# A change to a kernel

A Trainium2 kernel in raw Bass. Each change is traced through the code before it is run; then its result is given, and at the end why.

## The inputs

From the reference program:

~~~python
D_MODEL = 1024
BATCH = 1
SEQ = 512
DEPTH = 1
NSA_HEADS = 16
NSA_KV_GROUPS = 2
NSA_HEADS_PER_GROUP = NSA_HEADS // NSA_KV_GROUPS
NSA_HEAD_DIM = 64
CMP_BLOCK = 32
CMP_STRIDE = 16
CMP_HIDDEN = 256
SLC_BLOCK = 64
SLC_TOPN = 16
WINDOW = 512
Q_BLOCK = 128
ROPE_THETA = 500000.0
ROPE_DIM = NSA_HEAD_DIM // 4
FORCED_SCORE = 1.0e4
RET_HEADS = 8
RET_KEY_DIM = 64
RET_VAL_DIM = 128
RET_CHUNK = 128
RET_ROPE_THETA = 10000.0
D_FF = 2816
EPS = 1e-6
GN_EPS = 1e-5
NEG_INF = -1e30
NSA_Q_W = NSA_HEADS * NSA_HEAD_DIM
NSA_KV_W = NSA_KV_GROUPS * NSA_HEAD_DIM
NSA_GATE_W = 3 * NSA_HEADS
RET_QK_W = RET_HEADS * RET_KEY_DIM
RET_V_W = RET_HEADS * RET_VAL_DIM
IN_WIDTHS = (NSA_Q_W, NSA_KV_W, NSA_KV_W, NSA_KV_W, NSA_KV_W, NSA_KV_W, NSA_KV_W,
             NSA_GATE_W, RET_QK_W, RET_QK_W, RET_V_W, RET_V_W, 2 * D_MODEL)
D_IN = sum(IN_WIDTHS)
CHUNK = 64
D_MIX = D_MODEL
DIFF_HEADS = 4
DIFF_QK_DIM = 64
DIFF_V_DIM = 2 * DIFF_QK_DIM
DIFF_WIDTH = DIFF_HEADS * DIFF_V_DIM
def setup_inputs(seed=0):
    out = dict(first_inputs(seed))
    for name, value in second_inputs(seed + 1).items():
        if name != "x":
            out[name + "_2"] = value
    return out
def setup_inputs(seed=0):
    import zlib
    import numpy as np
    out = dict(_drawn_inputs(seed))
    spreads = {}
    factors = {'ffn1_norm': 5.458,
     'mix_norm': 4.074,
     'cmp_pos_emb': 3.727,
     'ret_gn_gain': 8.0,
     'ffn2_norm': 7.522,
     'final_norm': 2.933,
     'rel_bias_2': 3.162,
     'ada_b_2': 4.879,
     'norm_g_2': 3.673,
     'diff_q_norm_2': 8.0,
     'diff_k_norm_2': 8.0,
     'diff_lambda_2': 5.944,
     'diff_sub_norm_2': 4.576,
     'mla_q_a_norm_2': 8.0,
     'mla_kv_a_norm_2': 8.0,
     'w_uq_2': 3.551,
     'w_uk_2': 3.914,
     'mla_q_norm_2': 8.0,
     'mla_k_norm_2': 8.0}
    for name, (base, spread) in spreads.items():
        noise = np.random.default_rng([zlib.crc32(name.encode()), seed]).standard_normal(out[name].shape)
        drawn = base * np.exp(spread * noise) if base else spread * noise
        out[name] = __import__('jax').numpy.asarray(drawn.astype(out[name].dtype))
    for name, factor in factors.items():
        out[name] = (out[name] * factor).astype(out[name].dtype)
    return out
~~~

## The kernel

This version passes the check below. Parts that the changes do not touch are left out, as marked.

~~~python
from contextlib import ExitStack
import math
import numpy as np
import concourse.bass as bass
from concourse import mybir
F32 = mybir.dt.float32
F32R = mybir.dt.float32r
BF16 = mybir.dt.bfloat16
I32 = mybir.dt.int32
ALU = mybir.AluOpType
ACT = mybir.ActivationFunctionType
AX = mybir.AxisListType.X
P = 128
S = 512
D = 1024
KD = D // P
NT = S // P
# ... lines 18 to 24 left out
GROUPS = 2
# ... lines 26 to 81 left out
        seen = np.zeros((P, NCP), np.float32)
# ... lines 83 to 97 left out
def build(nc, A, out):
    ctx = ExitStack()
    with ctx:
        ctx.enter_context(nc.allow_non_contiguous_dma(reason="short vectors of one number a feature"))
        names = {}
        def sem(name):
            if name not in names:
                names[name] = ctx.enter_context(nc.semaphore(name))
            return names[name]
        base = [16512]
        def at(name, shape, dt, offset=None):
            size = int(np.prod(shape[1:])) * 4
            if offset is None:
                offset = base[0]
                base[0] += (size + 31) // 32 * 32
            assert offset + size <= 229344, (name, offset + size)
            return nc.alloc_sbuf_tensor_at(name, shape, dt, offset=offset)
        cst = at("cst", [P, C_END], F32)
        col = at("col", [P, G_END], F32)
        mstat = at("mstat", [P, 2, 16], F32)
        x = at("x", [P, KD, S], F32)
        h_hi = at("h_hi", [P, KD, S], F32R)
        h_lo = at("h_lo", [P, KD, S], F32R)
        xg = at("xg", [P, KD, S], F32, base[0] - KD * S * 4)
        w_raw = [at(f"w_raw{i}", [P, 2048], F32) for i in range(2)]
        w_hi = [at(f"w_hi{i}", [P, 2048], F32R) for i in range(2)]
        w_lo = [at(f"w_lo{i}", [P, 2048], F32R) for i in range(2)]
        ARENA = base[0]
        KB = 1024
        u_hi = at("u_hi", [P, HALF_F, S], F32R, ARENA)
        u_lo = at("u_lo", [P, HALF_F, S], F32R, ARENA + 22 * KB)
        silu = [at(f"silu{i}", [P, S], F32, ARENA + (44 + 2 * i) * KB) for i in range(2)]
        act_f = at("act_f", [P, S], F32, ARENA + 48 * KB)
        ada_sum = at("ada_sum", [P, 3 * D], F32, ARENA + 50 * KB)
        ada_w = [at(f"ada_w{i}", [P, 3 * D // 2], F32, ARENA + 62 * KB + i * 6 * KB) for i in range(3)]
        sq = [at(f"sq{i}", [P, S], F32, ARENA + (84 + 2 * i) * KB) for i in range(2)]
        std = at("std", [P, S], F32, ARENA + 88 * KB)
        sq_w = [at(f"sq_w{i}", [P, S], F32, ARENA + (50 + 2 * i) * KB) for i in range(2)]
        sqsum_w = at("sqsum_w", [P, S], F32, ARENA + 54 * KB)
        std_w = at("std_w", [P, S], F32, ARENA + 56 * KB)
        rsx = at("rsx", [P, S], F32, ARENA + 96 * KB)
        rs = std
        tmp = at("tmp", [P, S], F32, ARENA + 92 * KB)
        tmp2 = at("tmp2", [P, S], F32, ARENA + 94 * KB)
        sqsum = at("sqsum", [P, S], F32, ARENA + 80 * KB)
        swapped = [at(f"swapped{i}", [P, S], F32, ARENA + kb * KB) for i, kb in enumerate((94, 27, 90, 32))]
        sqg = [at(f"sqg{i}", [P, S], F32, ARENA + (60 + 2 * i) * KB) for i in range(2)]
        sqgsum = at("sqgsum", [P, S], F32, ARENA + 64 * KB)
        rsf = at("rsf", [P, S], F32, ARENA + 78 * KB)
        xin = at("xin", [P, NT, D], F32, ARENA)
        xsq = at("xsq", [P, D], F32, ARENA + 84 * KB)
        xstat = at("xstat", [P, 3, NT], F32, ARENA + 98 * KB + 32)
        vrow = at("vrow", [N_VEC, P], F32, ARENA + 16 * KB)
        a_hi = at("a_hi", [P, KD, S], F32R, ARENA)
        a_lo = at("a_lo", [P, KD, S], F32R, ARENA + 16 * KB)
        N0 = ARENA + 32 * KB
        qT = at("qT", [P, KD, S], F32, N0)
        kv_c = at("kv_c", [P, 2, S], F32, N0 + 16 * KB)
        kv_s = at("kv_s", [P, 2, S], F32, N0 + 20 * KB)
        kz = at("kz", [P, 2, GROUPS, S], F32, N0 + 24 * KB)
        mask = at("mask", [P, S], F32, N0 + 32 * KB)
        vtok = at("vtok", [P, NT, 256], F32, N0 + 40 * KB)
        gates = at("gates", [P, NT, 48], F32, N0 + 44 * KB)
        T3 = at("T3", [P, 2, 16, NROW], F32, ARENA)
        w1 = at("w1", [P, 16, 256], F32, ARENA + 8 * KB + 256)
        w1v = [at(f"w1v{i}", [P, n, 256], F32, o) for i, (n, o) in enumerate(((8, ARENA + 84 * KB), (4, ARENA + 80 * KB), (4, N0 + 34 * KB)))]
        hid = at("hid", [P, 256], F32, ARENA + 25 * KB)
        posT = at("posT", [P, 2, 16], F32, ARENA + 25 * KB)
        pos_tok = at("pos_tok", [16, P], F32, ARENA + 26 * KB + 64)
        gl = [at(f"gl{i}", [P, 256], F32, ARENA + (27 + i) * KB) for i in range(2)]
        hidT = at("hidT", [P, 2, 2, GROUPS, NCP], F32, ARENA + 29 * KB)
        w2 = at("w2", [P, 2, 2, 128], F32, ARENA + 30 * KB)
        hrep = at("hrep", [P, 2, GROUPS, 4, NCP], F32, N0 + 20 * KB)
        kcz = at("kcz", [P, 2, GROUPS, NCP], F32, N0 + 45 * KB)
        kcr = at("kcr", [P, GROUPS, NCP], F32, N0 + 45 * KB + 512)
        vcz = at("vcz", [P, 4, GROUPS, DH], F32, ARENA + 78 * KB)
        pTc = at("pTc", [P, NT, 4, P], F32, N0 + 16 * KB)
        sc = [at(f"sc{i}", [P, HEADS, NCP], F32, N0 + (34 + 2 * i) * KB) for i in range(2)]
        sstat = at("sstat", [P, 3, HEADS], F32, N0 + 38 * KB)
# ... lines 177 to 182 stand in the diff
        dec = [at(f"dec{i}", [P, S], F32, N0 + (40 + 2 * i) * KB)[:, :] for i in range(2)] + [cst[:, C_COSN:C_COSN + S], cst[:, C_SINN:C_SINN + S]]
        rS = [at(f"rS{i}", [P, S], F32, N0 + (44, 46, 36, 38)[i] * KB) for i in range(4)]
        rsum = at("rsum", [P, NT, 4], F32, ARENA + 98 * KB)
        rstd = at("rstd", [P, S], F32, N0 + 38 * KB)
        rinv = at("rinv", [P, S], F32, N0 + 44 * KB)
        ro = at("ro", [P, RH, S], F32, ARENA + 80 * KB)
        r_hi = at("r_hi", [P, KD, S], F32R, N0)
        r_lo = at("r_lo", [P, KD, S], F32R, N0 + 16 * KB)
        rout = at("rout", [P, S], F32, N0 + 36 * KB)
        rsil = [at(f"rsil{i}", [P, S], F32, N0 + (32, 34, 40, 42)[i] * KB) for i in range(4)]
        m_hi = at("m_hi", [P, KD, S], F32R, ARENA + 64 * KB)
        m_lo = at("m_lo", [P, KD, S], F32R, ARENA + 80 * KB)
        sg = [cst[:, C_COSN:C_COSN + S], cst[:, C_SINN:C_SINN + S]]
        mixed, mt = cst[:, C_COSR:C_COSR + S], cst[:, C_SINR:C_SINR + S]
        ang = [at(f"ang{i}", [P, S], F32, ARENA + (50 + 2 * i) * KB) for i in range(4)]
        posi = at("posi", [P, S], I32, ARENA + 58 * KB)
        poci = at("poci", [P, NT], I32, ARENA + 76 * KB)
        rbt = at("rbt", [32, 4], F32, ARENA + 76 * KB + 64)
        sc_f = at("sc_f", [P, KD], F32, ARENA + 82 * KB)
        lamt = at("lamt", [P, 8], F32, ARENA + 76 * KB + 192)
        step = [at(f"step{i}", [P, S], BF16, ARENA + (16 + i) * KB) for i in range(STEPS)]
        bout = [at(f"bout{i}", [P, S], F32, ARENA + (28 + 2 * i) * KB) for i in range(2)]
        EARLY = 16
        first_step = [at(f"first_step{i}", [P, S], BF16, ARENA + (66 + i if i < 6 else 42 + i) * KB) for i in range(EARLY)]
        step_of = lambda i: first_step[i] if i < EARLY else step[(i - EARLY) % STEPS]
        hn = [tmp, tmp2, sqg[0], sqg[1]]
        thr = at("thr", [P, P], F32, ARENA + 72 * KB)
        dcol = at("dcol", [P, 4], F32, ARENA + 72 * KB + 512)
        dsig = at("dsig", [P, 4], F32, ARENA + 72 * KB + 544)
        wf = at("wf", [P, 48], F32, ARENA + 73 * KB)
        wsig = at("wsig", [P, 48], F32, ARENA + 73 * KB + 512)
        step_w = [at(f"step_w{i}", [P, 48], BF16, ARENA + 74 * KB + 512 + 192 * i) for i in range(6)]
        step_r = at("step_r", [P, 48], F32, ARENA + 74 * KB + 512 + 192 * 6)
        tsig = at("tsig", [P, P], F32, ARENA + 74 * KB)
        nsq = [at(f"nsq{i}", [P, S], F32, ARENA + (80 + 2 * i) * KB) for i in range(4)]
        rs_rows = [at("rs_rows0", [P, S], F32R, 16512 + 4 * C_SWAP), at("rs_rows1", [P, S], F32R, ARENA + 90 * KB)]
        pick = at("pick", [P, 64], F32R, 16512 + 4 * C_PERM)
        pick_wide = at("pick_wide", [P, 2, 4, 64], F32R, ARENA + 68 * KB)
        cosM, sinM = cst[:, C_COSN:C_COSN + S], cst[:, C_SINN:C_SINN + S]
        posb, pen = cst[:, C_COSR:C_COSR + S], cst[:, C_SINR:C_SINR + S]
        lim = col[:, G_MISC:G_MISC + NT]
        neglam = col[:, G_LAM:G_LAM + 1]
        dq = at("dq", [P, 4, S], F32, ARENA)
        dk = at("dk", [P, 4, S], F32, ARENA + 8 * KB)
        dv = at("dv", [P, NT, 512], F32, ARENA + 32 * KB)
        cqt = at("cqt", [P, 2, S], F32, ARENA + 40 * KB)
        ckr = at("ckr", [P, 2, S], F32, ARENA + 44 * KB)
        c_hi = at("c_hi", [P, 3, S], F32R, ARENA + 48 * KB)
        c_lo = at("c_lo", [P, 3, S], F32R, ARENA + 54 * KB)
        qm = at("qm", [P, 6, S], F32, ARENA + 60 * KB)
        kn = at("kn", [P, 4, S], F32, ARENA + 72 * KB)
        vm = at("vm", [P, NT, 512], F32, ARENA + 16 * KB)
        hidden = [pen] + [at(f"hidden{i}", [P, S], F32, ARENA + (52 + 2 * i) * KB)[:, :] for i in range(2)] + [posb]
        bias = at("bias", [P, NT, S], F32, ARENA + 40 * KB)
        latent2 = at("latent2", [P, 2, S], F32, ARENA + 56 * KB)
        latent_out = [cosM, sinM, latent2[:, 0, :], latent2[:, 1, :]]
        diff = at("diff", [P, 4, S], F32, ARENA + 72 * KB)
        diff_out = [diff[:, i, :] for i in range(4)]
        gate_out = [at(f"gate_out{i}", [P, S], F32, ARENA + (60 + 2 * i) * KB) for i in range(2)]
        z_hi = at("z_hi", [P, KD, S], F32R, ARENA + 16 * KB)
# ... lines 243 to 250 left out
        bank = [ctx.enter_context(nc.psum_tensor(f"bank{i}", [P, S], F32)) for i in range(4)]
# ... lines 252 to 257 left out
        first_slab, first_acc = {}, {}
# ... lines 259 to 261 left out
        def stage(name, items, accs):
            first_slab[name] = len(slabs)
            first_acc[name] = n_acc[0]
# ... lines 265 to 291 left out
        stage("rqk", [cols_slab(wi, (c, c + 256)) for c in range(W_RQ, W_RV, 256)], 8)
# ... lines 293 to 331 left out
        for i, name in enumerate(names_in_order):
            s1 = first_slab[names_in_order[i + 1]] if i + 1 < len(names_in_order) else len(slabs)
            a1 = first_acc[names_in_order[i + 1]] if i + 1 < len(names_in_order) else n_acc[0]
            ns = s1 - first_slab[name]
            acc_after += [first_acc[name] + (a1 - first_acc[name]) // ns * (j + 1) for j in range(ns)]
# ... lines 337 to 345 left out
        acc_full, acc_free = sem("acc_full"), sem("acc_free")
# ... lines 347 to 362 left out
        pair_units = lambda hp, ts: [(hp, t, br) for t in ts for br in range(2)]
        second = pair_units(1, (3, 0, 2, 1))
        UNITS = pair_units(0, range(NT))
# ... lines 366 to 371 left out
        for hp in range(2, 8):
            UNITS += [(hp, OUTER, 0), (hp, 3, 0), (hp, 1, BOTH), (hp, 3, 1), (hp, OUTER, 1)]
        def parts_of(u):
            hp, t, br = UNITS[u]
            tiles = [(0, br), (2, br)] if t == OUTER else [(t, 0), (t, 1)] if br == BOTH else [(t, br)]
            parts, at_col = [], 0
            for tile, branch in tiles:
                parts.append((tile, branch, slice(at_col, at_col + (tile + 1) * P)))
                at_col += (tile + 1) * P
            return parts
        widths = lambda u: parts_of(u)[-1][2].stop
        U0 = len(UNITS)
        score_bank = lambda u: bank[2 * (u % 2):2 * (u % 2) + 2] if u < U0 else bank[2 - 2 * (u % 2):4 - 2 * (u % 2)]
        FIRST = [min(u for u in range(U0) if UNITS[u][0] == hp) for hp in range(8)]
        FULL_AT = {COMPRESSED: 0}
        for hp in range(1, 8):
            FULL_AT[max(u for u in range(U0) if UNITS[u][0] == hp)] = hp
# ... lines 389 to 391 left out
        attended = lambda u: u + 1 - sum(1 for w in UNITS[:u + 1] if w[0] is None)
        @block.sync
        def _(sp):
# ... lines 395 to 402 left out
            for i in range(10):
                src = qT[:, i, :] if i < 8 else kv_s[:, i - 8, :]
                tile = i if i < 8 else i + 2
                (late if tile % 2 else early).setdefault(first_slab["qk"] + tile // 2, []).append((src, 8, first_acc["qk"] + tile + 1))
            for i in range(8):
                (late if i % 2 else early).setdefault(first_slab["rqk"] + i // 2, []).append(((rq, rk)[i // 4][:, i % 4, :], 32, first_acc["rqk"] + i + 1))
            late[first_slab["cq"] + 1] = [(ckr[:, 1, :], 32, first_acc["cq"] + 4)]
            late[first_slab["uq"]] = [(qm[:, j, :], 32, first_acc["uq"] + j + 1) for j in (4, 5)]
            def swap_halves(src, half, evacuated):
                r = count.get("swaps", 0)
                count["swaps"] = r + 1
                sp.wait_ge(acc_free, evacuated)
# ... lines 415 to 422 left out
            for s, (parts, kt, w) in enumerate(slabs):
                for tile in late.get(s - 4, []):
# ... lines 425 to 441 left out
                for tile in early.get(s - 3, []):
# ... lines 443 to 448 left out
                if s == first_slab["qk"] + 1:
                    sp.wait_ge(acc_full, first_acc["qk"])
                    load(pos_tok[:, :], A["cmp_pos_emb"][0].rearrange("(c j) d -> c (j d)", j=2), "pos_tok_landed")
                    load(w1[:, :, :], A["cmp_k_w1"][0].rearrange("(c p) n -> p c n", p=P), "cmp_landed")
                    for i, n2 in enumerate(("cmp_k_w2", "cmp_v_w2")):
                        for dup in range(2):
                            load(w2[:, i, :, 64 * dup:64 * dup + 64], A[n2][0].rearrange("(c p) n -> p c n", p=P), "cmp_landed")
                if s == first_slab["qk"] + 3:
                    sp.wait_ge(sem("rs_ready"), 2)
                    c0 = 0
                    for buf in w1v:
                        n = buf.shape[1]
                        load(buf[:, :, :], A["cmp_v_w1"][0].rearrange("(c p) n -> p c n", p=P)[:, c0:c0 + n, :], "cmp_landed")
                        c0 += n
                if s == first_slab["zg"] + 1:
                    for i in range(2):
                        sp.wait_ge(sem(f"bias_stored{i}"), 128)
                    for h in range(4):
                        for t in range(NT):
                            if h:
                                sp.wait_ge(sem("nm_ready"), attended(U0 - 1) + 13 + 4 * h + t)
                            else:
                                sp.wait_ge(sem("s_full"), U0 + 8)
                            load(bias[:, t, :], bias_dram[h, t * P:(t + 1) * P, :], f"bias_landed{t}")
                if s == first_slab["ffn1_up1"] + 3:
                    sp.wait_ge(sem("ada_used"), 16)
                    for i in range(2):
                        load(gate_b[32 * i:32 * i + 1, :], A["ada_b_2"][0:1, 2 * D + S * i:2 * D + S * i + S], "gate_b_landed")
                if s == first_slab["ffn1_down1"] + 4:
                    sp.wait_ge(sem("mod_rows_ready"), 3)
                    for j in range(6):
                        q = 32 * (j % 4)
                        load(mod_dram[j * S:(j + 1) * S].rearrange("(o n) -> o n", o=1), mod_rows[j // 4][q:q + 1, :], "mod_stored")
                if s == first_slab["ffn1_down1"] + 6:
                    sp.wait_ge(sem("mod_stored"), 16 * 6)
                    load(mod_turn[:, :], mod_dram[0:2 * D].rearrange("(k p) -> k p", p=P), "mod_landed")
                if s == first_slab["zg"] + 2:
                    sp.wait_ge(sem("nm_ready"), attended(U0 + 19))
                    load(gate_row[:, :], mod_dram[2 * D:3 * D].rearrange("(o n) -> o n", o=1).broadcast_to([P, D]), "gate_landed")
                for pair, at_slab in enumerate((first_slab["rv"], first_slab["rv"], first_slab["rg"], first_slab["rg"] + 1)):
                    if s == at_slab:
                        if pair < 2:
                            sp.wait_ge(sem("o_free"), 8)
                        else:
                            sp.wait_ge(sem("r_m"), 8 * (pair - 1))
                        for h in (2 * pair, 2 * pair + 1):
                            load(dec[h % 4], A["decay"][h], f"dec_landed{h % 4}")
                if s == first_slab["ffn2_up0"] + 2:
                    sp.wait_ge(acc_full, first_acc["ffn2_up0"])
                    load(posi[:, :], A["positions_2"][0:1, :].broadcast_to([P, S]), "pos_landed")
                    load(poci[:, :], A["positions_2"][0].rearrange("(t p) -> p t", p=P), "pos_landed")
                    load(rbt[:, :], A["rel_bias_2"], "pos_landed")
            for i in range(2 * NT):
                cols, t = slice(i // NT * 512, i // NT * 512 + 512), i % NT
                sp.wait_ge(sem("osb_ready"), i + 1)
                sp.dma_start(out[0, t * P:(t + 1) * P, cols], osb[:, t, cols]).then_inc(sem("out_stored"), 16)
            sp.wait_ge(sem("out_stored"), 32 * NT)
        @block.gpsimd
        def _(pool):
            def weigh(u):
                hp, t, br = UNITS[u]
                pool.wait_ge(sem("sum_ready"), attended(u))
                for i, (t, b, cols) in enumerate(parts_of(u)):
# ... lines 512 to 520 stand in the diff
                if 4 * h + i > 8:
                    pool.wait_ge(sem("late_split"), 4 * h + i - 8)
                if i == 0:
                    ins = pool.tensor_sub(q_lo[:, h, :], qm[:, h, :], q_hi[h])
                elif i == 1:
                    ins = pool.tensor_sub(k_lo[:, h, :], kn[:, h, :], k_hi[h])
                elif i == 2:
                    ins = pool.tensor_sub(q_rope[h][other, :], qm[own, 4 + h // 2, :], q_rope[h][own, :])
                else:
                    ins = pool.tensor_sub(kp_lo[h], kp[h], kp_hi[h])
                ins.then_inc(sem("late_split"), 1)
            for h in (2, 3):
                for i in range(4):
                    low_part(h, i)
            pool.wait_ge(sem("hidden_ready"), 1)
            for i in range(16):
                t = i % 4
                pool.wait_ge(sem(f"bias_landed{t}"), 16 * (i // 4 + 1))
                pool.wait_ge(sem("p_ready"), attended(U0 + 13 + i))
                pool.tensor_add(bias[:, t, :], bias[:, t, :], hidden[t]).then_inc(sem("bias_ready"), 1)
        count = {}
        def tick(ins, name):
            ins.then_inc(sem(name), 1)
            count[name] = count.get(name, 0) + 1
            return count[name]
        UNITS2 = [(kind, h, t) for kind in (1, 0) for h in range(4) for t in range(NT)]
        eps_sum = lambda v: col[:, G_MOD + v - 16:G_MOD + v - 15]
        cq0, dq0, uq0, dkb0, ukv0 = (first_acc[n] for n in ("cq", "dqa", "uq", "dkb", "ukv"))
        FIRST_FOURS = 4
        FOURS = {2: 3, 3: 2, 4: 3, 5: 2, 6: 3, 7: 3, 8: 2, 9: 3, 10: 1, 16: 3, 17: 3}
        WIDE = [("q", 0), ("k", 0), ("qp", 0), ("q", 1), ("k", 1), ("qp", 1), ("q", 2), ("k", 2)]
        sum_row = lambda r: cst[:, C_Z1 + 31 - r:C_Z1 + 63 - r]
        sum_pair = lambda r: cst[:, C_Z2 + 30 - 2 * r:C_Z2 + 62 - 2 * r]
        sum_rope = cst[:, C_ZK - 4:C_ZK + 28]
        wide_bank = lambda n: bank[4] if n < 3 else bank[6 + (n - 3) % 2] if n < 11 else bank[5 - 2 * (n - 11)] if n < 13 else bank[5] if n < 21 else bank[4 + (n - 21) % 2]
        @block.scalar
        def _(act):
            slab_at = [0]
            def split_next():
                s = slab_at[0]
                if s >= len(slabs):
                    return
                slab_at[0] += 1
                act.wait_ge(s_raw[s % 2], landed[s])
                if s >= 2:
                    act.wait_ge(acc_full, acc_after[s - 2])
                n = slabs[s][1] * slabs[s][2]
                act.activation(w_hi[s % 2][:, 0:n], w_raw[s % 2][:, 0:n], ACT.Copy).then_inc(s_hi, 1)
            def split_quarter(i):
                s = slab_at[0]
                if i == 0:
                    act.wait_ge(s_raw[s % 2], landed[s])
                    act.wait_ge(acc_full, acc_after[s - 2])
                own = slice(i * slabs[s][1] * slabs[s][2] // 4, (i + 1) * slabs[s][1] * slabs[s][2] // 4)
                ins = act.activation(w_hi[s % 2][:, own], w_raw[s % 2][:, own], ACT.Copy)
                if i == 3:
                    ins.then_inc(s_hi, 1)
                    slab_at[0] += 1
            def each_slab(name, tile_work, per_slab, first=0):
                a = first_acc[name]
                i = names_in_order.index(name)
# ... lines 582 to 588 left out
            def square(n, k):
                act.wait_ge(acc_free, first_acc[(None, "ffn1_down1", "wout", "ffn2_down1")[n]] + k + 1)
# ... lines 591 to 599 left out
            def high(n, k):
                act.wait_ge(acc_free, first_acc[("xT", "ffn1_down1", "wout")[n]] + k + 1)
# ... lines 602 to 634 left out
            def norm_square(src):
                q = count.get("ssq", 0)
# ... lines 637 to 672 left out
            def ffn(f, n):
                def gate(i, a):
                    if f == "ffn2" and a < first_acc["ffn2_down0"]:
                        prepare(i)
                    if i % 2 == 0:
                        m = count.get("act_gate", 0)
                        act.wait_ge(acc_free, a + 1)
                        tick(act.activation(silu[m % 2][:, :], silu[m % 2][:, :], ACT.Silu), "act_gate")
                for half in range(2):
                    each_slab(f"{f}_up{half}", gate, 2, 1 - half)
                    if f == "ffn2" and half:
                        for i in range(KD):
                            split_next()
                            tile_done(n)(i, first_acc["ffn2_down1"] + i)
# ... lines 687 to 718 left out
            def exps(u, spans, maps, scale):
                act.wait_ge(sem("nm_ready"), attended(u))
# ... lines 721 to 731 left out
            def evac(u, n, maps):
                act.wait_ge(sem("pt_full"), u + 1)
                if u >= 2:
                    act.wait_ge(sem("pv_done"), attended(u - 2))
                act.activation(PTm[u % 2][:, 0:maps, 0:n], turned[:, 0:maps, 0:n], ACT.Copy).then_inc(sem("pt_evac"), 1)
            def exps1(u):
                hp, t, br = UNITS[u]
                if hp is not None:
                    exps(u, [cols for _, _, cols in parts_of(u)], 2, -1.0)
# ... lines 741 to 744 left out
            def evac1(u):
                hp, t, br = UNITS[u]
                if hp is not None:
# ... lines 748 to 759 left out
            each_slab("rqk", nothing, 2)
# ... lines 761 to 766 left out
            def value_rows(i, a):
                s, t = i // 4, i % 4
                act.wait_ge(acc_full, a + 1)
                act.wait_ge(acc_free, a)
# ... lines 771 to 775 left out
                ins.then_inc(acc_free, 1)
# ... lines 777 to 779 left out
            def rg(i, a):
                if i < 3:
                    pair_moments(1 + i)
                if i:
                    act.wait_ge(acc_free, a)
# ... lines 785 to 789 left out
            rg(RH, first_acc["merge"])
            def merge(i, a):
                if i % 2 == 0:
                    j = i // 2
                    act.wait_ge(acc_free, a + 1)
# ... lines 795 to 820 left out
            def latent_squares(i, a):
                if i == 0:
                    act.wait_ge(acc_free, cq0 + 3)
# ... lines 824 to 832 left out
                if i == 4:
                    act.wait_ge(acc_free, dq0 + 4)
# ... lines 835 to 837 left out
            def key_squares(i, a):
                if i == 0:
                    act.wait_ge(acc_free, dq0 + 6)
# ... lines 841 to 844 left out
            def query_squares(i, a):
                if i == 0:
                    act.wait_ge(acc_free, uq0 + 4)
# ... lines 848 to 850 left out
            def rest_squares(i, a):
                if i == 0:
                    bias_out(14)
                    bias_out(15)
                    act.wait_ge(acc_free, dkb0 + 2)
# ... lines 856 to 860 left out
                if i == 7:
                    act.wait_ge(acc_free, ukv0 + 4)
                    for h in (0, 2, 1, 3):
                        norm_square(kn[:, h, :])
            def high_part(h, i):
                own = slice(64 * (h % 2), 64 * (h % 2) + 64)
# ... lines 867 to 871 left out
                elif i == 2:
                    ins = act.activation(q_rope[h][own, :], qm[own, 4 + h // 2, :], ACT.Copy)
# ... lines 874 to 876 left out
            def diff_values(i, a):
# ... lines 878 to 883 left out
                act.wait_ge(acc_free, a)
                s, t = i // 4, i % 4
                act.activation(dv[:, t, s * 256:(s + 1) * 256], bank[a % 4][:, 0:256], ACT.Copy, scale=col[:, G_RST + t:G_RST + t + 1]).then_inc(acc_free, 1)
# ... lines 887 to 902 left out
            def head_out(i):
                act.wait_ge(sem("pv_done"), attended(U0 - 1) + 4 * i + 4)
# ... lines 905 to 921 left out
            def zg(i, a):
# ... lines 923 to 925 left out
                act.wait_ge(acc_free, a + 1)
# ... lines 927 to 934 left out
        def _(pe):
# ... lines 936 to 941 left out
            def open_acc():
                a = acc_at[0]
                if a >= 4:
                    pe.wait_ge(acc_free, a - 3)
# ... lines 946 to 953 left out
            def feature_tile(wh, wl, k0, kt, cols, src, width=P, ready=None, between=None, steps=None):
                o = open_acc()
                for k in range(kt):
# ... lines 957 to 962 left out
                    ins = mm3(o[0:width, :], (wh[:, k0 + k, cols], wl[:, k0 + k, cols]), (src[0][:, k, :], src[1][:, k, :]),
                              k == 0, k == kt - 1)
                close_acc(ins)
            def first_tiles(wh, wl, places, src, ready, between=None):
                o = [open_acc()]
                a = acc_at[0] + 1
                pe.wait_ge(acc_free, a - 3)
                o.append(bank[a % 4])
                for k in range(KD):
# ... lines 972 to 974 left out
                    for i, (k0, cols) in enumerate(places):
                        ins = mm3(o[i][:, :], (wh[:, k0 + k, cols], wl[:, k0 + k, cols]), (src[0][:, k, :], src[1][:, k, :]),
# ... lines 977 to 995 left out
            def norm_sum(weights, quarter, start, stop, again=False):
                q = count.get("smm", 0)
# ... lines 998 to 1002 left out
            def widen(batch, quarter, row, n=1):
                j = count.get("wide_full", 0)
# ... lines 1005 to 1037 left out
            def opening_tiles():
# ... lines 1039 to 1041 left out
                for i in range(2):
                    pe.wait_ge(acc_free, acc_at[0] + i - 3)
# ... lines 1044 to 1101 left out
                wh, wl = use_slab()
                if i == 0:
                    first_tiles(wh, wl, ((0, slice(0, P)), (0, slice(P, 2 * P))), (h_hi, h_lo), ("h_ready", 8))
                    big_norm(1)
                    continue
                for j in range(2):
                    feature_tile(wh, wl, 0, KD, slice(j * P, (j + 1) * P), (h_hi, h_lo))
                    m = 2 * i + j - 1
                    if m == 1:
                        pe.wait_ge(sem("rs_ready"), 2)
                        for t in range(NT):
                            ins = pe.matmul(bank[6][:, t:t + 1], rsx[0:1, t * P:(t + 1) * P], ones[0:1, 0:1], start=True, stop=True)
                        ins.then_inc(sem("rst_full"), 1)
                    if m == 3:
                        pe.wait_ge(sem("mod_landed"), 16)
                        pe.wait_ge(sem("rst_ready"), 1)
                        pe.transpose(bank[7][:, 32:48], mod_turn[:, :], ident[0:16, 0:16]).then_inc(sem("mod_full"), 1)
                    if m == 5:
                        pe.wait_ge(sem("pos_tok_landed"), 16)
                        pe.wait_ge(sem("rst_ready"), 1)
                        pe.transpose(bank[6][:, 0:16], pos_tok[:, :], ident[0:16, 0:16]).then_inc(sem("posT_full"), 1)
            a0 = acc_at[0]
            for half in range(2):
                wh, wl = use_slab()
                for t in range(NT):
                    if half == 0:
                        pe.wait_ge(acc_free, a0 + t - 3)
                    tokens = slice(t * P, (t + 1) * P)
                    for k in range(4):
                        ins = mm3(bank[(a0 + t) % 4][:, 0:304], (h_hi[:, 4 * half + k, tokens], h_lo[:, 4 * half + k, tokens]),
                                  (wh[:, k, :], wl[:, k, :]), half == 0 and k == 0, half == 1 and k == 3)
                    if half:
                        close_acc(ins)
            pe.wait_ge(sem("cmp_landed"), 16 * 8)
            pe.wait_ge(sem("T3_ready"), 17)
            def compress(c, first=False, last=False):
                for i in range(2):
                    w = w1[:, c, :] if i == 0 else w1v[0][:, c, :] if c < 8 else w1v[c // 4 - 1][:, c % 4, :]
                    ins = pe.matmul(bank[7][64 * i:64 * i + NROW, 0:256], T3[:, i, c, :], w, start=first, stop=last)
                return ins
            def turn_hidden():
                pe.wait_ge(sem("hid_cmp_ready"), 1)
                for c in range(2):
                    ins = pe.transpose(bank[7][:, 256 + c * P:256 + c * P + P], hid[:, c * P:(c + 1) * P], ident)
                ins.then_inc(sem("hidT_full"), 1)
            def compressed():
                pe.wait_ge(sem("hidT_ready"), 5)
                for c in range(2):
                    pe.matmul(bank[7][:, 0:64], w2[:, 0, c, :], hidT[:, c, 0, :, :], start=c == 0, stop=c == 1)
                for g in range(GROUPS):
                    for c in range(2):
                        ins = pe.matmul(bank[7][:, 128 + 64 * g:192 + 64 * g], hrep[:, c, g, :, :],
                                        w2[:, 1, c, 0:64], start=c == 0, stop=c == 1)
                ins.then_inc(sem("cmp_kv"), 1)
            def scores(u):
                hp, t, br = UNITS[u]
                if u >= 2:
                    pe.wait_ge(sem("p_exp"), u - 1)
                if hp is None:
                    pe.wait_ge(sem("rope_done"), 11)
# ... lines 1162 to 1167 stand in the diff
                    for e in range(2):
                        r = slice(64 * e, 64 * e + 64)
                        ins = pe.matmul(bank[2 * (u % 2) + e][:, cols], qT[r, hp, t * P:(t + 1) * P], kz[r, b, hp // 4, 0:(t + 1) * P],
                                        start=True, stop=True)
                ins.then_inc(sem("s_full"), 1)
            def turn(u, blocks, maps):
                pe.wait_ge(sem("p_ready"), attended(u))
                if u:
                    pe.wait_ge(sem("pt_evac"), u)
                for i in range(maps):
                    if i:
                        pe.wait_ge(sem("p1_ready"), attended(u))
                    for b in range(blocks):
                        ins = pe.transpose(bank[4 + i][:, b * P:(b + 1) * P], Pm[u % 2][:, i, b * P:(b + 1) * P], ident)
                ins.then_inc(sem("pt_full"), 1)
            def turn1(u):
                hp, t, br = UNITS[u]
                if hp is not None:
                    turn(u, widths(u) // P, 2)
                    return
                pe.wait_ge(sem("cmp_p"), t + 1)
                pe.wait_ge(sem("pt_evac"), u)
                for j in range(4):
                    ins = pe.transpose(bank[4][:, j * P:(j + 1) * P], sc[t % 2][:, 4 * j:4 * j + 4, :], ident)
                ins.then_inc(sem("pt_full"), 1)
            def values(u):
                hp, t, br = UNITS[u]
                place = lambda e, t: bank[6 + hp % 2][64 * e:64 * e + 64, t * P:(t + 1) * P]
                if hp is not None:
                    pe.wait_ge(sem("pt_evac"), u + 1)
                    if u >= 2 and u in FIRST:
                        pe.wait_ge(sem("o_free"), hp - 1)
                    for t, branch, cols in parts_of(u):
                        c = 128 * branch + 64 * (hp // 4)
                        for b in range(t + 1):
                            k = cols.start // P + b
                            for e in range(2):
                                ins = pe.matmul(place(e, t), vtok[:, b, c:c + 64], PTm[u % 2][:, e, k * P:(k + 1) * P],
                                                start=u in FIRST and k == 0, stop=False)
                    ins.then_inc(sem("pv_done"), 1)
                if u in FULL_AT:
                    hp = FULL_AT[u]
                    if hp == 0:
                        pe.wait_ge(sem("pt_evac"), u + 1)
                    for t in range(NT):
                        for e in range(2):
                            h = 2 * hp + e
                            ins = pe.matmul(place(e, t), vcz[:, h % 4, hp // 4, :], pTc[:, t, h // 4, :], start=False, stop=t == NT - 1)
                    ins.then_inc(sem("pair_full"), 1)
            for c in range(8, 12):
                ins = compress(c, first=c == 8)
            ins.then_inc(sem("w1v_used"), 1)
            pe.wait_ge(acc_free, first_acc["rqk"])
            scores(0)
            scores(1)
            for c in range(8):
                ins = compress(c)
            ins.then_inc(sem("w1v_used"), 1)
            def split_tile(o, wh, wl, ks):
                for k in ks:
# ... lines 1228 to 1285 left out
            for half in range(2):
                a0 = acc_at[0]
                for part in range(2):
                    wh, wl = use_slab()
                    for t in range(NT):
                        if part == 0:
                            pe.wait_ge(acc_free, a0 + t - 3)
# ... lines 1293 to 1366 left out
            def beside():
# ... lines 1368 to 1373 left out
                for _ in range(FOURS.get(slot, 0) - 1):
# ... lines 1375 to 1418 left out
            between = lambda: bias_four if FOURS.get(slot_at[0], 0) else None
# ... lines 1420 to 1451 left out
            def scores2(v):
# ... lines 1453 to 1455 left out
                if v == 0:
                    pe.wait_ge(acc_free, first_acc["zg"] - 3)
# ... lines 1458 to 1474 left out
                ins.then_inc(sem("s_full"), 1)
# ... lines 1476 to 1492 left out
            pe.wait_ge(acc_free, first_acc["zg"] - 1)
# ... lines 1494 to 1531 left out
            for i in range(1, KD):
# ... lines 1533 to 1535 left out
                if i == 1:
                    pe.wait_ge(sem("o_free"), 16)
                    pe.wait_ge(acc_free, first_acc["zg"] + 1)
# ... lines 1539 to 1553 left out
            for half in range(2):
                a0 = acc_at[0]
                for part in range(2):
                    wh, wl = use_slab()
                    for t in range(NT):
                        if part == 0:
                            pe.wait_ge(acc_free, a0 + t - 3)
# ... lines 1561 to 1572 left out
        def _(dve):
# ... lines 1574 to 1581 left out
            def free(ins, n=1):
                ins.then_inc(acc_free, n)
            freed = lambda: dve.wait_ge(acc_free, acc_at[0])
            low_at = [0]
            def weights_low(quarter=None):
# ... lines 1587 to 1591 left out
                if quarter is not None and quarter < 3:
                    own = slice(quarter * n // 4, (quarter + 1) * n // 4)
                    dve.tensor_sub(w_lo[s % 2][:, own], w_raw[s % 2][:, own], w_hi[s % 2][:, own])
                    return
                low_at[0] += 1
                if quarter is not None:
                    own = slice(3 * n // 4, n)
                    dve.tensor_sub(w_lo[s % 2][:, own], w_raw[s % 2][:, own], w_hi[s % 2][:, own]).then_inc(s_lo, 1)
# ... lines 1600 to 1611 left out
            def add_square(n, k):
                s_, t_ = (sq_w, sqsum_w) if n == 2 else (sq, sqsum)
                dve.wait_ge(sem("dve_seq"), count.get("dve_seq", 0))
# ... lines 1615 to 1655 left out
            def rope(src, cos, sin, dsts):
                r = swap_of(count.get("rope_done", 0))
                other = swap_buf(r)[:, :]
                done(dve.tensor_mul(tmp[:, :], src, cos))
                dve.wait_ge(sem(f"swap_landed{r % 2}"), 64 * (r // 2 + 1))
                done(dve.tensor_mul(other, other, sin))
                for i, (dst, q) in enumerate(dsts):
                    ins = dve.tensor_add(dst, tmp[q[0]:q[1], :], other[q[0]:q[1]])
# ... lines 1664 to 1677 left out
            def scaled(dst, src, g, name="dve_seq"):
                j = count.get("wide_used", 0)
# ... lines 1680 to 1794 left out
            def ffn(f, n):
                for half in range(2):
                    for m in range(HALF_F):
                        i = count.get("hid_ready", 0)
# ... lines 1799 to 1836 left out
            def rope_key(i):
                rope(kv_s[:, i, :], cosN, sinN,
                     [(kz[64 * e:64 * e + 64, i, g, :], (64 * g, 64 * g + 64)) for g in range(GROUPS) for e in range(2)])
            for j in range(12):
                scale_tile((qT[:, j, :] if j < 8 else (kv_c, kv_s)[(j - 8) // 2][:, j % 2, :]))
# ... lines 1842 to 1851 left out
                if 1 <= j <= 8:
                    rope(qT[:, j - 1, :], cosN, sinN, [(qT[:, j - 1, :], (0, P))])
                if j == 7:
                    dve.wait_ge(sem("posT_full"), 1)
                    for g in range(GROUPS):
                        for odd in range(2):
                            done(dve.tensor_copy(posT[64 * g:64 * g + 64, odd, :], bank[6][64 * odd:64 * odd + 64, 0:16]))
                if j >= 8 and j < 10:
                    i = j - 8
                    for g in range(GROUPS):
# ... lines 1862 to 1905 left out
            def compressed_rope():
                ends = [cst[:, c + 31:c + S:16].unsqueeze(1).to_broadcast([P, GROUPS, NCMP]) for c in (C_COSN, C_SINN)]
                turned = bank[7][:, 0:64].rearrange("p (g n) -> p g n", g=GROUPS)[:, :, 0:NCMP]
# ... lines 1909 to 1915 left out
            def cmp_peaks(u, t):
# ... lines 1917 to 1919 left out
                dve.wait_ge(sem("s_full"), u + 1)
# ... lines 1921 to 1937 left out
            def neg_scores(u, i, cols, add, scale, j=0):
                s_, m = score_bank(u)[i][:, cols], 8 * j + 2 + i
                return dve.tensor_tensor_reduce(s_, s_, add, -scale, 3.0e38, ALU.add, ALU.min, mstat[:, u % 2, m:m + 1])
            def peaks(u):
                hp, t, br = UNITS[u]
                front = u - 1 if u and u != 4 and UNITS[u - 1][0] is not None else None
                if hp is None:
# ... lines 1945 to 1948 left out
                dve.wait_ge(sem("s_full"), u + 1)
                parts = parts_of(u)
                for j, (t, _, cols) in enumerate(parts):
                    neg_scores(u, 0, cols, mask[:, S - (t + 1) * P:S], SCALE, j)
                if front is not None:
                    sums(front, 2)
                for j, (t, _, cols) in enumerate(parts):
                    ins = neg_scores(u, 1, cols, mask[:, S - (t + 1) * P:S], SCALE, j)
                tick(ins, "nm_ready")
            def sums(u, maps):
                dve.wait_ge(sem("p_exp"), u + 1)
                both = len(parts_of(u)) if u < U0 else 1
                stat = mstat[:, u % 2, :].rearrange("p (j c) -> p j c", j=2)[:, 0:both, :]
                tick(dve.reciprocal(stat[:, :, 6:6 + maps], stat[:, :, 4:4 + maps]), "sum_ready")
            def pair_high(hp):
                dve.wait_ge(sem("pair_full"), hp + 1)
                done(dve.tensor_copy(a_hi[:, hp, :], bank[6 + hp % 2][:, :]))
            def pair_low(hp):
                done(dve.tensor_sub(a_lo[:, hp, :], bank[6 + hp % 2][:, :], a_hi[:, hp, :]), "o_free")
            def weigh_second(u):
                hp, t, br = UNITS[u]
                dve.wait_ge(sem("sum_ready"), attended(u))
                for i, (t, b, cols) in enumerate(parts_of(u)):
                    p_, g1 = Pm[u % 2][:, 1, cols], 6 * hp + 4 + b
# ... lines 1973 to 2113 left out
            def spread(what, i):
                if what == "k":
                    j = count.get("wide_used", 0)
# ... lines 2117 to 2123 left out
            def low_part(h, i):
                own, other = (slice(64 * e, 64 * e + 64) for e in (h % 2, 1 - h % 2))
# ... lines 2126 to 2130 left out
                elif i == 2:
                    ins = dve.tensor_sub(q_rope[h][other, :], qm[own, 4 + h // 2, :], q_rope[h][own, :])
# ... lines 2133 to 2135 left out
            def evacuate(dst, t=None):
                slot = slot_at[0]
                slot_at[0] += 1
                for _ in range(STEPS_BEFORE.get(slot, 0)):
# ... lines 2140 to 2179 left out
                for _ in range(STEPS_BEHIND.get(slot, 0)):
# ... lines 2181 to 2203 left out
            def peaks2(v):
# ... lines 2205 to 2209 left out
                dve.wait_ge(sem("s_full"), u + 1)
# ... lines 2211 to 2221 left out
                tick(dve.tensor_scalar(mstat[:, u % 2, 7:8], mstat[:, u % 2, 6:7], sum0, neglam, ALU.mult, ALU.mult), "sum_ready")
                tick(dve.tensor_scalar(eps_sum(v), sum0, P * EPS, sum0, ALU.mult, ALU.mult), "dve_seq")
            def weigh2(v):
# ... lines 2225 to 2227 left out
                if kind == 0:
                    dve.wait_ge(sem("sum_ready"), attended(u))
                    tick(dve.scalar_tensor_tensor(p0, Pm[u % 2][:, 1, :], mstat[:, u % 2, 7:8], p0, ALU.mult, ALU.add), "p_ready")
                    return
                sums(u, 1)
                dve.wait_ge(sem("sum_ready"), attended(u))
                tick(dve.tensor_scalar(p0, p0, mstat[:, u % 2, 6:7], None, ALU.mult), "p_ready")
# ... lines 2235 to 2281 left out
            for i in range(2 * NT):
                cols, t = slice(i // NT * 512, i // NT * 512 + 512), i % NT
# ... lines 2284 to 2287 left out
                free(dve.tensor_mul(o, take()[:, :], gate_row[:, cols]))
                freed()
                done(dve.tensor_add(osb[:, t, cols], osb[:, t, cols], o), "osb_ready")
# ... lines 2291 to 2311 left out
~~~

## The check

Each version is built for the chip and then run in the instruction-level simulator with its race detector on. The run must end, and the outputs must be finite and agree with the reference within bounds. A version can fail by a data race, a semaphore race, a deadlock, NaN or inf, wrong values, a read of memory that it has not written, or a refusal by the build. The simulator fills memory that was never written with NaN and refuses most reads of bytes that still belong to an earlier tile.

## Change 1, to the kernel above

~~~diff
--- before.py
+++ after.py
@@ -177,6 +177,9 @@
         kct = [at(f"kct{i}", [P, GROUPS, NCP], F32, N0 + 38 * KB + 512 + 256 * i) for i in range(2)]
         Pm = [at(f"Pm{i}", [P, 2, S], F32, ARENA + (80 + 4 * i) * KB) for i in range(2)]
         PTm = [at(f"PTm{i}", [P, 2, S], F32, ARENA + (88 + 4 * i) * KB) for i in range(2)]
+        kz_hi = at("kz_hi", [P, 2, GROUPS, S], F32R, ARENA - 24 * KB)
+        kz_lo = at("kz_lo", [P, 2, GROUPS, S], F32R, ARENA - 8 * KB)
+        q_pair = [[at(f"q_pair{i}{e}", [P, S], F32R, ARENA + (12 + 2 * i + 16 * e) * KB) for e in range(2)] for i in range(2)]
         rq = at("rq", [P, 4, S], F32, N0)
         rk = at("rk", [P, 4, S], F32, N0 + 8 * KB)
         rv = at("rv", [P, NT, 1024], F32, N0 + 16 * KB)
@@ -512,9 +515,40 @@
                     p_, g0 = Pm[u % 2][:, 0, cols], 6 * hp + 1 + b
                     ins = pool.tensor_scalar(p_, p_, mstat[:, u % 2, 8 * i + 6:8 * i + 7], gates[:, t, g0:g0 + 1], ALU.mult, ALU.mult)
                 ins.then_inc(sem("p_ready"), 1)
+            def key_part(i):
+                b, g = i // 4, i // 2 % 2
+                if i == 0:
+                    pool.wait_ge(acc_free, first_acc["rqk"])
+                if i % 2 == 0:
+                    pool.tensor_copy(kz_hi[:, b, g, :], kz[:, b, g, :]).then_inc(sem("k_high"), 1)
+                else:
+                    pool.wait_ge(sem("k_high"), i // 2 + 1)
+                    pool.tensor_sub(kz_lo[:, b, g, :], kz[:, b, g, :], kz_hi[:, b, g, :]).then_inc(sem("k_split"), 1)
+            def query_part(hp, i):
+                e = i % 2
+                own, other = slice(64 * e, 64 * e + 64), slice(64 - 64 * e, 128 - 64 * e)
+                q, pair = qT[own, hp, :], q_pair[hp % 2][e]
+                if i < 2:
+                    if i == 0 and hp >= 4:
+                        pool.wait_ge(sem("s_full"), FIRST[hp - 1])
+                    pool.tensor_copy(pair[own, :], q).then_inc(sem("q_high"), 1)
+                    pool.wait_ge(sem("q_high"), 2 * (hp - 2) + e + 1)
+                else:
+                    pool.wait_ge(sem("q_high"), 2 * (hp - 2) + e + 1)
+                    pool.tensor_sub(pair[other, :], q, pair[own, :]).then_inc(sem("q_split"), 1)
+                    pool.wait_ge(sem("q_split"), 2 * (hp - 2) + e + 1)
+            QUERY_PARTS = {12: [(2, 0), (2, 1)], 14: [(2, 2)], 16: [(2, 3)]}
+            for hp in range(3, 8):
+                QUERY_PARTS.update({FIRST[hp - 1] - 1: [(hp, 0), (hp, 1)], FIRST[hp - 1]: [(hp, 2)], FIRST[hp - 1] + 1: [(hp, 3)]})
             for u in range(U0):
                 if UNITS[u][0] is not None:
                     weigh(u)
+                if 2 <= u < 10:
+                    key_part(u - 2)
+                if u in QUERY_PARTS:
+                    pool.wait_ge(sem("p_ready"), attended(u))
+                for hp, i in QUERY_PARTS.get(u, []):
+                    query_part(hp, i)
             def low_part(h, i):
                 own, other = (slice(64 * e, 64 * e + 64) for e in (h % 2, 1 - h % 2))
                 pool.wait_ge(sem("head_hi"), 4 * h + i + 1)
@@ -1162,6 +1196,19 @@
                     for m in range(8):
                         ins = pe.matmul(bank[2 * (u % 2)][:, 2 * m * NCP:2 * (m + 1) * NCP], qT[:, m, t * P:(t + 1) * P],
                                         kcz[:, :, m // 4, :], start=True, stop=True)
+                    ins.then_inc(sem("s_full"), 1)
+                    return
+                if hp >= 2:
+                    if u in FIRST:
+                        pe.wait_ge(sem("k_split"), 4)
+                        pe.wait_ge(sem("q_split"), 2 * hp - 2)
+                    for t, b, cols in parts_of(u):
+                        queries, keys = slice(t * P, (t + 1) * P), slice(0, (t + 1) * P)
+                        for e in range(2):
+                            pe.matmul(bank[2 * (u % 2) + e][:, cols], q_pair[hp % 2][e][:, queries], kz_hi[:, b, hp // 4, keys], start=True, stop=False)
+                        for e in range(2):
+                            r = slice(64 * e, 64 * e + 64)
+                            ins = pe.matmul(bank[2 * (u % 2) + e][:, cols], q_pair[hp % 2][e][r, queries], kz_lo[r, b, hp // 4, keys], start=False, stop=True)
                     ins.then_inc(sem("s_full"), 1)
                     return
                 for t, b, cols in parts_of(u):
~~~

### Trace

1. The hunks.
- Hunk 1 adds `kz_hi` at ARENA-24K, `kz_lo` at ARENA-8K (8 KiB each) and four 2 KiB `q_pair` tiles at ARENA+12K, +14K, +28K and +30K, all F32R.
- Hunk 2 adds Pool work: `key_part(0..7)` at u=2..9, and `query_part(hp, i)` at u=12, 14, 16 and around `FIRST[hp-1]`. Its new semaphores are `k_high`, `k_split`, `q_high`, `q_split`.
- Hunk 3 makes `scores(u)` for hp >= 2 use two F32R matmuls per head in banks 2(u%2)+e, with `k_split` and `q_split` waits.

2. What owns the key bytes? Below ARENA sit `w_raw0, w_raw1, w_hi0, w_hi1, w_lo0, w_lo1`, 8192 bytes each. ARENA-24K is therefore `w_hi[1]`, and ARENA-8K is `w_lo[1]`. Each new key tile is 2*2*512*4 = 8192 bytes, an exact fit. Could PE still be reading a slab there? `pool.wait_ge(acc_free, first_acc["rqk"])` demands that every accumulator before rqk has been evacuated, so the matmuls of the last odd slab are done. The entry side is closed.

3. Exit side: which write takes `w_hi[1]` back? In `split_next` the gate is `acc_after[s - 2]`, which the attention does not delay. The protection must be program order. ACT calls `each_slab("rqk", nothing, 2)` after the attention helpers, and its `exps` waits `nm_ready`, which DVE gives after `s_full` of that unit. A split issued after the last `exps` is thus ordered behind the last reads of `kz_hi`. Whether a split of an odd slab sits inside the loop lies in left-out lines (748 to 759); the parity of the first rqk slab lies in other left-out lines. The printed lines show no such call inside attention. This stays the chief unseen point.

4. What owns the query bytes? `a_hi` starts at ARENA with 2 KiB per pair, so +12K and +14K are `a_hi[6]` and `a_hi[7]`; +28K and +30K are `a_lo[6]` and `a_lo[7]`. Could `pair_high(6)` overwrite queries still in use? `q_pair[0]` serves hp 2, 4, 6. `pair_high(6)` waits `pair_full >= 7`, signalled after the last values of pair 6, which follow all scores of pair 6. Pair 7 and `q_pair[1]` stand the same way, so no live query is lost.

5. Earlier tenants: `w1` covers 8.25K to 24.25K, `gl1` 28K to 29K, `swapped1` 27K to 29K, `hidT` 29K to 30K, `w2` 30K to 32K. The first Pool write is at u=12, after `sum_ready` for the units through 12, hence after `scores` of the latest attended one. The printed `compress` calls precede the later scores in PE order, and matmuls complete in order per the Trainium skill's TensorE page. `compressed()`, the reader of `hidT` and `w2`, must precede the first `hp is None` unit, whose scores wait `rope_done >= 11`. The exact positions of those units are left out (366 to 371). With eight units of pair 0 first and u=12 as the first write, a completed compression is likely, though not fully printed.

6. Counts for keys. i=0 copies and raises `k_high` to 1; i=1 waits 1 and raises `k_split` to 1. i=6 raises `k_high` to 4; i=7 waits 4 and raises `k_split` to 4. PE waits 4, so all four subtractions have finished whatever their order. Each subtraction waits for its copy's completion, which answers the warning on the Trainium skill's GPSIMD page that consecutive Pool instructions are no barrier.

7. Counts for queries. hp=2: `q_high` 1, 2, then `q_split` 1, 2; PE waits 2*2-2 = 2. hp=5: waits 7, 8; PE wants 8. hp=7: waits 11, 12; PE wants 12. Each hp ends on 2*hp-2, and every increment is followed by its own wait on Pool, so no foreign increment can meet these waits.

8. Reuse of `q_pair` between pairs. The guard `if i == 0 and hp >= 4` waits `s_full >= FIRST[hp - 1]`. Units 0 to FIRST[hp-1]-1 include every unit of pair hp-2, the previous user of the same parity. Example: eight pair-0 units, four compressed and eight pair-1 units would put FIRST[2]=20 and FIRST[3]=25. Then hp=4 waits 25 before overwriting `q_pair[0]`, last read at unit 24. hp=2 and hp=3 have no predecessor.

9. Deadlock? Parts for hp come at FIRST[hp-1]-1, FIRST[hp-1] and FIRST[hp-1]+1, while scores need them at FIRST[hp], five units later. Pool at FIRST[hp-1]+1 needs only `sum_ready` of that unit, whose scores PE issued earlier. For hp=2, Pool ends at u=16 and PE needs it at FIRST[2], about 20. The added `p_ready` wait is for a value Pool has itself signalled. No cycle forms.

10. Does Pool see finished sources? At u=2 it has passed `sum_ready`, which follows PE scores that waited for the evacuation of all pre-rqk tiles. `kz` and `qT` are roped by DVE ahead of its attention work, in a queue that the Trainium skill calls strict FIFO. `rq` reuses the `qT` bytes only for rqk, while the last query copy is about u=41.

11. Arithmetic. `rope_key` writes each group into both halves (`for e in range(2)`), so the 128-row product of [q_hi; q_lo] with `kz_hi` gives q_hi k_hi + q_lo k_hi. For e=1 the halves swap, harmlessly. The second matmul, rows `r`, adds q_hi k_lo. Only q_lo k_lo is missing, the usual three-product form. The grouping hp//4 is kept.

12. PSUM. Per part: start on bank 2(u%2), start on the next bank, then one closing matmul on each. A later part's start clears bits of the whole bank, per the Trainium skill's PSUM page, but the earlier part's group is already closed and its data stays. The two row halves write different banks. `p_exp >= u-1` still guards bank reuse.

13. Operand legality. Pool touches only SBUF. The half-crossing `tensor_sub(pair[other, :], q, pair[own, :])` has the form of the existing `q_rope` subtraction on Pool: two inputs at one partition start, output in the other half. Copies into F32R appear already on ACT and DVE; no printed line puts one on Pool, a small residue. The compressed branch keeps its own `s_full` increment and return, and the new branch increments once.

14. Weighing: all printed counts, lifetimes and sums close. The riskiest new access is `kz_hi` in `w_hi[1]`, closed on entry by the `acc_free` wait and on exit by `each_slab("rqk", ...)` standing after the attention, with left-out lines as the remaining doubt. Were that doubt to bite, a data race would show first. The forecast is a pass.

Verdict before the run: it passes the check (chance of passing: 75 in 100).

### Result

The version passed the check. It also gave the right result on a Trainium2 chip.

## Why change 1 passed

A near version failed with a data race:

~~~text
RaceCondition: Serialization hazard (Pool instruction with Q7 core 4 reading SBUF partitions 64-79 then Pool instruction with Q7 core 0 reading SBUF partitions 64-79): the earlier instruction is Pool instruction #25 and engine Pool is only synchronized with Pool instructions through #24 when the current instruction issues; two Q7 cores both reading, or both writing, the same 16 SBUF partitions at the same time can corrupt data and hang the Pool engine (seen on trn2 hardware). Make the Pool engine wait for the earlier instruction's completion before it issues the current one.
Earlier instruction:
[cut]
~~~

From that version to this one:

~~~diff
--- before.py
+++ after.py
@@ -533,7 +533,9 @@
                         pool.wait_ge(sem("s_full"), FIRST[hp - 1])
                     pool.tensor_copy(pair[own, :], q).then_inc(sem("q_high"), 1)
+                    pool.wait_ge(sem("q_high"), 2 * (hp - 2) + e + 1)
                 else:
                     pool.wait_ge(sem("q_high"), 2 * (hp - 2) + e + 1)
                     pool.tensor_sub(pair[other, :], q, pair[own, :]).then_inc(sem("q_split"), 1)
+                    pool.wait_ge(sem("q_split"), 2 * (hp - 2) + e + 1)
             QUERY_PARTS = {12: [(2, 0), (2, 1)], 14: [(2, 2)], 16: [(2, 3)]}
             for hp in range(3, 8):
@@ -544,4 +546,6 @@
                 if 2 <= u < 10:
                     key_part(u - 2)
+                if u in QUERY_PARTS:
+                    pool.wait_ge(sem("p_ready"), attended(u))
                 for hp, i in QUERY_PARTS.get(u, []):
                     query_part(hp, i)
~~~

The fragile place is a query part whose operand starts at partition 64. For e=1, `pool.tensor_copy(pair[own, :], q)` reads `qT[64:128]`, so its Q7 core 0 reads partitions 64-79. The whole-width `tensor_scalar` of `weigh(u)` has core 4 on those partitions.

The near version's message names exactly that: core 4 reading 64-79, then core 0 reading 64-79, with Pool synchronized only through #24 while the earlier instruction is #25. The earlier one must therefore start at partition 0 and reach past 64, and the later one must start at 64. The pair is likely the weighing at u=12 and copy (2, 1); the message does not name it.

One line that prevents it is `pool.wait_ge(sem("p_ready"), attended(u))`: Pool waits for its own weighing to complete before issuing a query part.

The two waits added in `query_part`, on `q_high` and `q_split`, do the same in the other direction: each part finishes before the next part or the next `weigh`. What happens without those two alone was not run.

The Trainium skill's GPSIMD page adds that consecutive Pool instructions are no barrier between cores. This version also ran correctly on a chip.

The trace in hindsight. No step decided it by this cause. Step 6 cited the Pool warning only for copy then subtraction. Step 7 took the added waits as counts, and step 9 took the `p_ready` wait only as harmless. Step 13 noticed half-crossing operands but never mapped cores to partitions, so the hazard was never tested.

Step 10 is loose in "the last query copy is about u=41": with step 8's assumed FIRST[2]=20, FIRST[6]=40, so pair 7's copies run at u=39, and what runs at u=41 is the subtraction (7, 3), the last query part that reads `qT`.

Steps 3 and 5 rested on left-out lines or assumed unit positions; in step 8 only the example's unit numbers were assumed. The pass settles for this run the doubts on `w_hi[1]` reuse, on the old tenants and on F32R copies by Pool.

To carry over. When a change adds Pool instructions whose operands start at a partition other than 0 beside whole-width Pool instructions, count the Q7 cores from each operand's start.
